# A change to a kernel

A Trainium2 kernel in Tile for eight cores. Each change is traced through the code before it is run; then its result is given, and at the end why.

## The inputs

From the reference program:

~~~python
D_MODEL = 1024
BATCH = 1
SEQ = 1024
DEPTH = 1
CHUNK = 128
PLE_DIM = 256
A_HEADS = 8
A_HEAD_DIM = 64
A_WIDTH = A_HEADS * A_HEAD_DIM
B_GROUPS = 4
B_GROUP_DIM = 128
B_WIDTH = B_GROUPS * B_GROUP_DIM
C_GROUPS = 8
C_GROUP_DIM = 64
C_WIDTH = C_GROUPS * C_GROUP_DIM
CONV_WIDTH = 31
N_BRANCHES = 3
LN_EPS = 1e-5
DEEPNORM_ALPHA = (2 * DEPTH) ** 0.25
DEEPNORM_BETA = (8 * DEPTH) ** -0.25
IN_SIZES = (A_WIDTH, A_WIDTH, A_WIDTH, B_WIDTH, B_WIDTH, C_WIDTH, C_WIDTH, C_WIDTH,
            N_BRANCHES * D_MODEL, D_MODEL)
IN_WIDTH = sum(IN_SIZES)
kernel_name = "hybrid_gmlp_fnet_conformer_deepnorm"
_first_inputs = setup_float32
_narrow_inputs = setup_float32
~~~

The reference program's inputs, by name, type and shape, before any split over the cores:

~~~text
x: bfloat16 [1, 1024, 1024]
p: bfloat16 [1, 1, 1024, 256]
w_in: bfloat16 [1, 1024, 8192]
b_in: bfloat16 [1, 8192]
a_ln_g: bfloat16 [1, 512]
a_ln_b: bfloat16 [1, 512]
a_ws: bfloat16 [1, 8, 128, 128]
a_bs: bfloat16 [1, 8, 128]
c_conv_w: bfloat16 [1, 31, 512]
c_conv_b: bfloat16 [1, 512]
c_ln_g: bfloat16 [1, 512]
c_ln_b: bfloat16 [1, 512]
w_pa: bfloat16 [1, 512, 1024]
w_pb: bfloat16 [1, 512, 1024]
w_pc: bfloat16 [1, 512, 1024]
w_out: bfloat16 [1, 1024, 1024]
b_out: bfloat16 [1, 1024]
w_ple: bfloat16 [1, 256, 1024]
ln_g: bfloat16 [1, 1024]
ln_b: bfloat16 [1, 1024]
~~~

## The kernel

This version passes the check below.

~~~python
import numpy as np
import ml_dtypes
from concourse import bass, mybir
from concourse.libnrt import PhysicalAddress, get_dma_mask_from_physical, logical_to_physical_core_id
BF = mybir.dt.bfloat16
F32 = mybir.dt.float32
AF = mybir.ActivationFunctionType
OP = mybir.AluOpType
EPS = 1e-5
ALPHA = 2.0 ** 0.25
GROUPS = [list(range(8))]
def input_shard_spec():
    c8 = ("core_a", "core_b", "hbm")
    return {
        "c_conv_w": (None, None, c8),
        "c_conv_b": (None, c8),
        "c_ln_g": (None, c8),
        "c_ln_b": (None, c8),
        "p": (None, None, ("core_a", "core_b"), None),
    }
def _dbg(nc, name, ap):
    pass
def _consts():
    bf = ml_dtypes.bfloat16
    k = np.zeros((128, 2048), np.float64)
    off = {}
    pos = 0
    def put(name, m):
        nonlocal pos
        k[: m.shape[0], pos : pos + m.shape[1]] = m
        off[name] = (pos, m.shape[0], m.shape[1])
        pos += m.shape[1]
    j = np.arange(128)
    row = 2 * (j % 64) + j // 64
    perm = np.zeros((128, 128))
    perm[row, j] = 1
    put("perm", perm)
    put("ident", np.eye(128))
    put("mask", np.tile(np.eye(64), (2, 1)))
    for ee in range(2):
        s = np.zeros((31, 34))
        for mi in range(34):
            t = 31 + ee - mi
            if 0 <= t < 31:
                s[t, mi] = 0.5
        put(f"tap{ee}", s)
    split = pos
    ang = 2 * np.pi * np.outer(j, j) / 128
    put("cs", np.concatenate([np.cos(ang), np.sin(ang)], 1) / np.sqrt(128))
    put("mean", np.kron(np.eye(2), np.full((64, 64), 1 / 64)))
    put("blk2", np.kron(np.eye(2), np.full((64, 1), 1 / 64)))
    put("ones", np.ones((1, 128)))
    dft = np.zeros((2, 128, 2306))
    m = np.arange(512).reshape(256, 2).T.reshape(512)
    cc, sc = np.cos(ang) / np.sqrt(128), np.sin(ang) / np.sqrt(128)
    for h in range(2):
        for ft in range(2):
            a = 2 * np.pi * (np.outer(128 * ft + row, 2 * m + h) % 1024) / 1024
            dft[h, :, 1024 * ft : 1024 * ft + 512] = np.cos(a) / 32
            dft[h, :, 1024 * ft + 512 : 1024 * ft + 1024] = -np.sin(a) / 32
        dft[h, :, 2048:2304] = np.concatenate([-sc, cc] if h else [cc, sc], 1)
        dft[h, :, 2304] = 1 - 2 * h
        dft[h, :, 2305] = 2 - 2 * h
    return k[:, :pos].astype(bf), off, split, dft.astype(bf)
def kernel(tc, ins, outs):
    nc = tc.nc
    kc, off, split, dftc = _consts()
    kc_d = nc.inline_tensor(kc, name="kconst")
    dft_d = nc.inline_tensor(dftc, name="dftconst")
    sel_d = nc.inline_tensor(np.kron(np.eye(8), np.ones((1, 64))).astype(ml_dtypes.bfloat16), name="selconst")
    x, w_in, b_in = ins["x"], ins["w_in"], ins["b_in"]
    recvU = nc.dram_tensor("recvU", [8 * 8192], BF, kind="Internal")
    recvC = nc.dram_tensor("recvC", [8 * 8192], BF, kind="Internal")
    pid = nc.sync.partition_id()
    g = pid // 2
    h = pid % 2
    pp = nc.gpsimd.partition_id()
    gp = pp // 2
    with tc.sbuf_pool(name="sb", bufs=1) as sb, tc.psum_pool(name="ps", bufs=8) as ps:
        ntile = [0]
        def T(shape, dt=BF, name=None, tag=None):
            ntile[0] += 1
            return sb.tile(shape, dt, name=name or f"t{ntile[0]}", **({"tag": tag} if tag else {}))
        def PS(shape=(128, 512), dt=F32):
            ntile[0] += 1
            return ps.tile(list(shape), dt, name=f"ps{ntile[0]}", tag="bank")
        kt_ = T([128, kc.shape[1] - split], name="kc")
        permt = T([128, split], name="permt")
        def K(name):
            o, r, w = off[name]
            if o < split:
                return permt[0:r, o : o + w]
            return kt_[0:r, o - split : o - split + w]
        warm = T([128, 1], F32, "warm")
        nc.vector.memset(warm[:], 0.0)
        nc.scalar.activation(warm[:], warm[:], AF.Gelu_apprx_tanh)
        hp = T([128, 528], name="hp")
        nc.vector.memset(hp[:], 0.0)
        mhalf = T([128, 8], F32, "mhalf")
        nc.vector.memset(mhalf[:], -0.5)
        wz = T([128, 512], name="wz")
        nc.vector.memset(wz[:], 0.0)
        wps_ = PS()
        for i in range(17):
            nc.tensor.matmul(wps_[:, 0:128], lhsT=wz[:, 0:128], rhs=wz[:, 0:128], start=(i == 0), stop=(i == 16))
        nc.tensor.matmul(wps_[:], lhsT=wz[:, 0:128], rhs=wz[:], start=True, stop=True)
        ld = nc.sync.dma_start
        sd = nc.gpsimd.dma_start
        b2 = b_in[0]
        b2v = b2.rearrange("(a b) -> a b", b=512)
        cw = T([31, 64], name="cw")
        sd(out=cw[:], in_=ins["c_conv_w"][0])
        bvB = T([128, 64], name="bvB")
        sd(out=bvB[:], in_=b2[bass.ds(pp * 64 + 512, 64)].unsqueeze(0).to_broadcast([128, 64]))
        brow = T([16, 2, 64], name="brow")
        for s in range(2):
            sd(out=brow[3 * s : 3 * s + 3, :, :],
               in_=b2v[5 * s : 5 * s + 3, bass.ds(pp * 64, 64)].unsqueeze(1).to_broadcast([3, 2, 64]))
        for i, nm in enumerate(("c_conv_b", "c_ln_g", "c_ln_b")):
            sd(out=brow[6 + i : 7 + i, :, :], in_=ins[nm][0:1, :].unsqueeze(1).to_broadcast([1, 2, 64]))
        sd(out=brow[9:11, :, :], in_=b2v[3:5, bass.ds(gp * 128, 128)].rearrange("a (e c) -> a e c", e=2))
        hp_ = pp % 2
        sgn = T([128, 2], name="sgn")
        sd(out=sgn[:], in_=dft_d[bass.ds(hp_, 1), :, 2304:2306].rearrange("a p n -> (a p) n"))
        mrow = T([12, 128], name="mrow")
        b3 = b2[4096:7168].rearrange("(i h t d) -> h i t d", i=3, h=2, t=4)
        for i in range(3):
            sd(out=mrow[4 * i : 4 * i + 4, :], in_=b3[bass.ds(hp_, 1), i].rearrange("a t d -> (a t) d"))
        plb = T([128, 512], name="plb")
        sd(out=plb[:], in_=b2[bass.ds(hp_ * 512 + 7168, 512)].unsqueeze(0).to_broadcast([128, 512]))
        abs_ = T([8, 128], name="abs")
        sd(out=abs_[:], in_=ins["a_bs"][0])
        selt = T([8, 512], name="selt")
        sd(out=selt[:], in_=sel_d[:, :])
        ld(out=permt[:], in_=kc_d[:, 0:split])
        xnt = [T([128, 2, 1024], name=f"xn{b}") for b in range(4)]
        xn = [xnt[b // 2][:, b % 2, :] for b in range(8)]
        rcv = [[xnt[2 * w + gr][:].rearrange("p a b -> p (a b)").rearrange("p (r c) -> p r c", r=4) for gr in range(2)] for w in range(2)]
        wv3 = w_in[0].rearrange("(kt k) n -> k kt n", k=128)
        segs = {}
        def seg(nm, o, stride):
            t = T([128, 8, stride], name=f"w_{nm}")
            ld(out=t[:], in_=wv3[:, :, bass.ds((pid if stride == 64 else g) * stride + o, stride)])
            segs[nm] = t
        after = {3: [("glu", 3072, 64), ("val", 2560, 64)], 5: [("v", 512, 64)], 7: [("u", 0, 64)]}
        for b in range(8):
            ld(out=xn[b], in_=x[0, 128 * b : 128 * b + 128, :])
            for a in after.get(b, ()):
                seg(*a)
        ld(out=kt_[:], in_=kc_d[:, split:])
        seg("bz", 1536, 128)
        seg("cg", 3584, 64)
        seg("ag", 1024, 64)
        dft = T([128, 2306], name="dft", tag="r8c")
        ld(out=dft[:], in_=dft_d[bass.ds(h, 1), :, :].rearrange("a p n -> (a p) n"))
        seg("bg", 2048, 128)
        wm = T([128, 8, 3, 512], name="wm")
        for i in range(3):
            ld(out=wm[:, :, i, :], in_=wv3[:, :, bass.ds(h * 512 + (4096 + 1024 * i), 512)])
        xT, banks, wconv, bias, sg = _front(tc, nc, T, PS, K, xn, segs, bvB, wps_, brow, cw, sgn)
        grecv = T([128, 12, 128], BF, "grecv")
        paW = T([128, 2, 512], BF, "paW")
        vn = T([128, 8, 64], name="vn")
        ybT = T([128, 8, 64], name="ybT")
        with tc.collective(replica_groups=GROUPS, sems=11,
                           shared_outs=[recvU[:], recvC[:], vn[:], ybT[:], grecv[:], paW[:], *[t[:] for t in xnt]]) as cc:
            _body(tc, nc, locals())
        orow = outs[0][0].rearrange("(r m w) (n c) -> w n m r c", r=8, w=2, n=2)
        for w in range(2):
            for gr in range(2):
                for n in range(2):
                    (ld if n or not w else nc.scalar.dma_start)(
                        out=orow[w, n, :, 4 * gr : 4 * gr + 4, :], in_=rcv[w][gr][64 * n : 64 * n + 64])
def _front(tc, nc, T, PS, K, xn, segs, bvB, vbank, brow, cw, sgn):
    V, PE, AC, PL = (_InOrder(tc, e) for e in (nc.vector, nc.tensor, nc.scalar, nc.gpsimd))
    mm = PE.matmul
    xT = T([128, 8, 8, 128], name="xT")
    banks = {nm: PS() for nm in ("glu", "val")}
    banks["v"] = vbank
    def proj(nm, half):
        p = banks[nm]
        for kt in range(8):
            for e in range(2):
                mm(p[64 * e : 64 * e + 64, 256 * half : 256 * half + 256], lhsT=segs[nm][:, kt, :],
                                 rhs=xT[:, kt, 4 * half : 4 * half + 4, 64 * e : 64 * e + 64],
                                 start=(kt == 0), stop=(kt == 7), tile_position=(0, 64 * e), skip_group_check=True)
    def projv(blocks):
        p = banks["v"]
        for s in blocks:
            for kt in range(8):
                mm(p[:, 64 * s : 64 * s + 64], lhsT=xT[:, kt, s, :], rhs=segs["v"][:, kt, :],
                                 start=False, stop=(kt == 7), skip_group_check=True)
    ident = K("ident")
    BGLU, BZ = 4, 9
    def conv_weights():
        wps = PS([128, 34])
        for e in range(2):
            mm(wps[64 * e : 64 * e + 64, :], lhsT=cw[:], rhs=K(f"tap{e}"), start=True, stop=True, tile_position=(0, 64 * e))
        wsh = T([128, 34], BF, "wsh")
        V.tensor_copy(wsh[:], wps[:])
        wconv = T([128, 17, 128], BF, "wconv")
        PL.tensor_tensor(wconv[:].rearrange("p d (e c) -> p (d e) c", e=2), K("mask").unsqueeze(1).to_broadcast([128, 34, 64]),
                         wsh[:].unsqueeze(2).to_broadcast([128, 34, 64]), OP.mult)
        return wconv
    def biases():
        bps = PS([128, 48], BF)
        PE.transpose(bps[:, 0:11], brow[0:11].rearrange("r e c -> r (e c)"), ident[0:11, 0:11])
        bias = T([128, 16], F32, "bias")
        V.tensor_copy(bias[:, 0:11], bps[:, 0:11])
        sg = T([128, 4], F32, "sg")
        V.tensor_copy(sg[:, 0:2], sgn[:])
        V.tensor_scalar(sg[:, 2:3], bias[:, BZ : BZ + 1], sg[:, 1:2], None, OP.mult)
        V.tensor_scalar(sg[:, 3:4], bias[:, BGLU : BGLU + 1], 0.5, None, OP.mult)
        return bias, sg
    for b in range(8):
        tp = PS([128, 8, 128], BF)
        for kt in range(8):
            PE.transpose(tp[:, kt, :], xn[b][:, 128 * kt : 128 * kt + 128], K("perm"))
        V.tensor_copy(xT[:, 0:5, b, :], tp[:, 0:5, :])
        AC.copy(xT[:, 5:8, b, :], tp[:, 5:8, :])
        if b == 0:
            wconv = conv_weights()
        if b == 3:
            V.tensor_copy(banks["v"][:].rearrange("p (s d) -> p s d", s=8), bvB[:].unsqueeze(1).to_broadcast([128, 8, 64]))
        if b == 3:
            proj("glu", 0)
            proj("val", 0)
        if b == 5:
            projv(range(2))
            bias, sg = biases()
    projv(range(2, 6))
    proj("glu", 1)
    proj("val", 1)
    projv(range(6, 8))
    return xT, banks, wconv, bias, sg
def _body(tc, nc, L):
    hp, mhalf = L["hp"], L["mhalf"]
    (T, PS, K, xn, segs, brow, bvrow, cw, dft, wm, mrow, plb, abs_, selt, grecv, paW, xnt, rcv, xT, h, ld, wv3, b2) = (
        L[n] for n in "T PS K xn segs brow bvB cw dft wm mrow plb abs_ selt grecv paW xnt rcv xT h ld wv3 b2".split())
    recvU, recvC, vn, ybT, cc, ins, pid = (L[n] for n in "recvU recvC vn ybT cc ins pid".split())
    x = ins["x"]
    ident, perm, ones = K("ident"), K("perm"), K("ones")
    V, PE, AC, PL = (_InOrder(tc, e) for e in (nc.vector, nc.tensor, nc.scalar, nc.gpsimd))
    mm = PE.matmul
    ld = _InOrder(tc, nc.sync).dma_start
    wp = {}
    def load_wp(nm, parts=(0, 1)):
        if parts[0] == 0:
            wp[nm] = T([128, 4, 2, 512], BF, nm, "r8c" if nm == "w_pa" else None)
        for i in parts:
            ld(out=wp[nm][:, :, i, :],
               in_=ins[nm][0].rearrange("(kt k) n -> k kt n", k=128)[:, :, bass.ds((512 - h * 512) if i else h * 512, 512)])
    BU, BG_, BVAL, BGLU, BCG, BCONV, BLG, BLB, BZ, BBG = 0, 2, 3, 4, 5, 6, 7, 8, 9, 10
    mb = T([128, 12], F32, "mb")
    wconv, bias, sg = L["wconv"], L["bias"], L["sg"]
    def bcol(i):
        return bias[:, i : i + 1]
    def proj64(nm):
        p = PS()
        for kt in range(8):
            for e in range(2):
                mm(p[64 * e : 64 * e + 64, :], lhsT=segs[nm][:, kt, :], rhs=xT[:, kt, :, 64 * e : 64 * e + 64],
                   start=(kt == 0), stop=(kt == 7), tile_position=(0, 64 * e))
        return p
    p_glu = L["banks"]["glu"]
    tgl = T([128, 512], BF, "tgl", "s1kb")
    AC.activation(tgl[:], p_glu[:], AF.Tanh, bias=sg[:, 3:4], scale=0.5)
    tgl1 = T([128, 512], BF, "tgl1", "s1k")
    V.tensor_scalar(tgl1[:], tgl[:], 1.0, None, OP.add)
    p_val = L["banks"]["val"]
    V.scalar_tensor_tensor(hp[:, 8:520], p_val[:], bcol(BVAL), tgl1[:], OP.add, OP.mult)
    p_v = L["banks"]["v"]
    vs = T([128, 8, 64], name="vs")
    AC.activation(vs[:].rearrange("p s d -> p (s d)"), p_v[:], AF.Gelu_apprx_tanh)
    pl = PL.dma_start
    pp, hp_ = L["pp"], L["hp_"]
    wple = T([128, 2, 512], BF, "wple")
    pl(out=wple[:], in_=ins["w_ple"][0].rearrange("(kt k) n -> k kt n", k=128)[:, :, bass.ds(hp_ * 512, 512)])
    ws = T([128, 8, 128], BF, "ws")
    pl(out=ws[:].rearrange("p a k -> p (a k)"), in_=ins["a_ws"][0].rearrange("h (q a) k -> (h q) (a k)", a=8))
    pn = T([128, 2, 256], BF, "pn")
    pl(out=pn[:, 0, :], in_=ins["p"][0, 0, bass.ds(hp_ * 128, 128), :])
    pl(out=pn[:, 1, :], in_=ins["p"][0, 0, bass.ds(128 - hp_ * 128, 128), :])
    xpm = T([128, 8, 4, 128], name="xpm", tag="r8a")
    for kt in range(0, 8, 2):
        tmpx = T([128, 2, 4, 128], BF, "tmpx", "tmpx")
        V.tensor_scalar(tmpx[:], xT[:, kt : kt + 2, 4:8, :], sg[:, 0:1], None, OP.mult)
        V.tensor_tensor(xpm[:, kt : kt + 2], xT[:, kt : kt + 2, 0:4, :], tmpx[:], OP.add)
    p_c = PS()
    for d in range(17):
        mm(p_c[:], lhsT=wconv[:, 16 - d], rhs=hp[:, d : d + 512], start=(d == 0), stop=(d == 16))
    hc = T([128, 512], BF, "hc", "s1kb")
    AC.activation(hc[:], p_c[:], AF.Identity, bias=bcol(BCONV))
    p_u = proj64("u")
    us = T([128, 512], name="us")
    AC.activation(us[:], p_u[:], AF.Gelu_apprx_tanh, bias=bcol(BU))
    p_m = PS()
    mm(p_m[:], lhsT=K("mean"), rhs=hc[:], start=True, stop=True)
    dd = T([128, 512], name="dd")
    V.tensor_tensor(dd[:], hc[:], p_m[:], OP.subtract)
    sq = T([128, 512], name="sq")
    V.tensor_tensor(sq[:], dd[:], dd[:], OP.mult)
    p_z = PS()
    for kt in range(8):
        mm(p_z[:], lhsT=segs["bz"][:, kt, :], rhs=xpm[:, kt].rearrange("k f q -> k (f q)"), start=(kt == 0), stop=(kt == 7))
    zT = T([128, 512], name="zT")
    AC.activation(zT[:], p_z[:], AF.Identity, bias=sg[:, 2:3])
    p_var = PS([128, 8])
    for m in range(4):
        mm(p_var[:, 2 * m : 2 * m + 2], lhsT=sq[:, 128 * m : 128 * m + 128], rhs=K("blk2"), start=True, stop=True, skip_group_check=True)
    ve = T([128, 8], F32, "ve")
    V.tensor_scalar(ve[:], p_var[:], EPS, None, OP.add)
    pv = nc.vector.partition_id()
    hv = pv % 2
    xpar = T([128, 8, 512], name="xpar")
    for kt in range(0, 8, 4):
        V.tensor_copy(xpar[:, kt : kt + 4].rearrange("k kt (s j) -> k (kt s) j", s=8),
                      xT[:, kt : kt + 4].rearrange("k kt s j -> k (kt s) j")[:, :, bass.ds(hv * 64, 64)])
    rs = T([128, 8], F32, "rs")
    rsi = PL.tensor_tensor(rs[:], ve[:], mhalf[:], OP.pow)
    with tc.issue_after(rsi.ins):
        cc.remote_dma_broadcast_einops(vn[:], vs[:], remote_sem=cc.sems[1], rearrange="R (e m) S d -> S (m e) R d", sizes={"e": 2})
    lnv = T([128, 2, 512], BF, "lnv")
    pl(out=lnv[:, 0, :], in_=ins["a_ln_g"][0:1, :].to_broadcast([128, 512]))
    pl(out=lnv[:, 1, :], in_=ins["a_ln_b"][0:1, :].to_broadcast([128, 512]))
    xo = T([128, 2, 512], BF, "xo")
    xrow = x[0].rearrange("(s m w) (n c) -> s n m w c", s=8, w=2, n=2)
    for n in range(2):
        pl(out=xo[64 * n : 64 * n + 64], in_=xrow[bass.ds(pp, 1), n].rearrange("a m w c -> (a m) w c"))
    vecs = T([128, 3, 512], BF, "vecs")
    for i, nm in enumerate(("b_out", "ln_g", "ln_b")):
        for n in range(2):
            pl(out=vecs[64 * n : 64 * n + 64, i, :], in_=ins[nm][0:1, 512 * n : 512 * n + 512].to_broadcast([64, 512]))
    rsb = T([128, 8, 64], name="rsb")
    V.tensor_copy(rsb[:], rs[:].unsqueeze(2).to_broadcast([128, 8, 64]))
    p_cg = proj64("cg")
    cgs = T([128, 512], name="cgs")
    AC.activation(cgs[:], p_cg[:], AF.Silu, bias=bcol(BCG))
    p_pq = [PS(), PS()]
    for i, tab in enumerate((K("cs"), dft[:, 2048:2304])):
        for f in range(2):
            mm(p_pq[i][:, 256 * f : 256 * f + 256], lhsT=zT[:, 128 * (2 * i + f) : 128 * (2 * i + f) + 128], rhs=tab, start=True, stop=True, skip_group_check=True)
    pqB = T([128, 512], BF, "pqB")
    AC.copy(pqB[:], p_pq[1][:])
    pq = T([128, 2, 512], name="pq")
    V.tensor_tensor(pq[:, 0, :], p_pq[0][:], pqB[:], OP.add)
    V.tensor_tensor(pq[:, 1, :], p_pq[0][:], pqB[:], OP.subtract)
    p_r = PS()
    for m in range(4):
        mm(p_r[:, 128 * m : 128 * m + 128], lhsT=rsb[:, 2 * m : 2 * m + 2, :].rearrange("p a b -> p (a b)"), rhs=ident, start=True, stop=True, skip_group_check=True)
    nd = T([128, 512], BF, "nd", "s1k")
    V.tensor_tensor(nd[:], dd[:], p_r[:], OP.mult)
    sc = T([128, 512], name="sc")
    AC.activation(sc[:], nd[:], AF.Silu, bias=bcol(BLB), scale=bcol(BLG))
    yc = T([128, 512], name="yc")
    V.tensor_tensor(yc[:], sc[:],
                    cgs[:], OP.mult)
    xp2 = T([128, 8, 2, 2, 64], name="xp2")
    xTk = xT[:].rearrange("k kt s j -> k kt (s j)")
    pq_ = (pv // 2) * 2 + (1 - hv)
    for w in range(2):
        V.tensor_copy(xp2[:, :, w, 0, :], xTk[:, :, bass.ds(pv * 128 + 64 * w, 64)])
        V.tensor_copy(xp2[:, :, w, 1, :], xTk[:, :, bass.ds(pq_ * 128 + 64 * w, 64)])
    p_ag = proj64("ag")
    ags = T([128, 512], name="ags")
    AC.activation(ags[:], p_ag[:], AF.Silu, bias=bcol(BG_))
    ug = T([128, 512], name="ug")
    V.tensor_tensor(ug[:], us[:],
                    ags[:], OP.mult)
    p_y = PS()
    for mp in range(2):
        for f in range(2):
            for t in range(2):
                mm(p_y[:, 256 * mp : 256 * mp + 256], lhsT=pq[:, mp, 256 * f + 128 * t : 256 * f + 128 * t + 128],
                   rhs=dft[:, 1024 * f + 512 * t + 256 * mp : 1024 * f + 512 * t + 256 * mp + 256],
                   start=(f == 0 and t == 0), stop=(f == 1 and t == 1), skip_group_check=True)
    p_bg = PS()
    for kt in range(8):
        mm(p_bg[:], lhsT=segs["bg"][:, kt, :], rhs=xpar[:, kt, :], start=(kt == 0), stop=(kt == 7))
    bgs = T([128, 512], name="bgs")
    AC.activation(bgs[:], p_bg[:], AF.Silu, bias=bcol(BBG))
    yb = T([128, 512], name="yb")
    V.tensor_tensor(yb[:].rearrange("p (mi mp) -> p mp mi", mp=2), p_y[:].rearrange("p (mp mi) -> p mp mi", mp=2),
                    bgs[:].rearrange("p (mi mp) -> p mp mi", mp=2), OP.mult)
    blocks = "R (e d) S m -> S (R d e m)"
    ycf, ugf, ybf = (t[:].rearrange("p (s m) -> p s m", s=8) for t in (yc, ug, yb))
    rC, rU = (t[:].rearrange("(i r d j) -> r d i j", i=4, r=2, d=64) for t in (recvC, recvU))
    ugT = T([128, 4, 128], name="ugT")
    ycT = T([128, 4, 128], name="ycT")
    cc.remote_dma_broadcast_einops(recvC[:], ycf, remote_sem=cc.sems[0], rearrange=blocks, sizes={"e": 2})
    cc.remote_dma_broadcast_einops(recvU[:], ugf, remote_sem=cc.sems[10], rearrange=blocks, sizes={"e": 2})
    cc.remote_dma_broadcast_einops(ybT[:], ybf, remote_sem=cc.sems[2], rearrange="R f S j -> S f R j")
    cc.wait_inc(cc.sems[1], 16, acquire=[vn[:]])
    cc.wait_inc(cc.sems[0], 16, acquire=[recvC[:]])
    cc.wait_inc(cc.sems[10], 16, acquire=[recvU[:]])
    cc.wait_inc(cc.sems[2], 16, acquire=[ybT[:]])
    wpl = T([128, 8, 512], BF, "wpl", "r8a")
    ld(out=wpl[:], in_=wv3[:, :, bass.ds(h * 512 + 7168, 512)])
    load_wp("w_pc")
    for r in range(2):
        ld(out=ycT[64 * r : 64 * r + 64], in_=rC[r])
        ld(out=ugT[64 * r : 64 * r + 64], in_=rU[r])
    load_wp("w_pb")
    load_wp("w_pa")
    _dbg(nc, "yc", ycf)
    _dbg(nc, "yb", ybf)
    _dbg(nc, "ug", ugf)
    _dbg(nc, "vs", vs[:])
    V.tensor_copy(p_bg[:], plb[:])
    V.tensor_copy(p_ag[:], plb[:])
    pairm = T([128, 128], F32, "pairm")
    one_eps = T([1, 130], F32, "one_eps")
    V.memset(one_eps[:, 0:128], 1.0)
    V.memset(one_eps[:, 128:129], 0.0)
    V.memset(one_eps[:, 129:130], EPS)
    V.tensor_scalar(pairm[:].rearrange("p (n m) -> p n m", n=2), K("mask").unsqueeze(1).to_broadcast([128, 2, 64]), 1 / 1024, None, OP.mult)
    wsT = T([128, 8, 128], BF, "wsT")
    pw = PS([128, 8, 128], BF)
    for hh in range(8):
        PE.transpose(pw[:, hh, :], ws[:, hh, :], ident)
    for e in range(2):
        V.tensor_copy(wsT[:].rearrange("k h (e q a) -> k e h q a", e=2, a=4)[:, e],
                      pw[:].rearrange("k (a e) (h q) -> k e h q a", e=2, h=8)[:, e])
    bps2 = PS([128, 16], BF)
    PE.transpose(bps2[:, 0:12], mrow[:], ident[0:12, 0:12])
    V.tensor_scalar(mb[:], bps2[:, 0:12], 0.5, None, OP.mult)
    gt = T([128, 12, 128], name="gt")
    gsend = T([128, 12, 128], name="gsend")
    res = T([128, 2, 512], F32, "res")
    for w in range(2):
        V.scalar_tensor_tensor(res[:, w, :], xo[:, w, :], ALPHA, vecs[:, 0, :], OP.mult, OP.add)
    pt = PS([128, 2, 2, 128], BF)
    for s in range(2):
        for i in range(2):
            PE.transpose(pt[:, s, i, :], pn[:, s, 128 * i : 128 * i + 128], perm)
    pT = T([128, 2, 2, 2, 64], name="pT")
    for w in range(2):
        for s in range(2):
            V.tensor_scalar(pT[:, w, :, s, :], pt[:, s, :, 64 * w : 64 * w + 64], 0.5, None, OP.mult)
    for grp in range(6):
        p = PS()
        for i in range(2):
            t = 2 * grp + i
            for kt in range(8):
                mm(p[:, 256 * i : 256 * i + 256], lhsT=wm[:, kt, t // 4, 128 * (t % 4) : 128 * (t % 4) + 128],
                   rhs=xp2[:, kt].rearrange("k w s m -> k (w s m)"), start=(kt == 0), stop=(kt == 7), skip_group_check=True)
        for i in range(2):
            t = 2 * grp + i
            pw_ = p[:, 256 * i : 256 * i + 256].rearrange("p (w s m) -> p s w m", w=2, s=2)
            AC.activation(gt[:, t, :].rearrange("p (w m) -> p w m", w=2), pw_[:, 0], AF.Tanh, bias=mb[:, t : t + 1], scale=0.5)
            last_gate = AC.activation(gsend[:, t, :].rearrange("p (w m) -> p w m", w=2), pw_[:, 1], AF.Tanh, bias=mb[:, t : t + 1], scale=0.5)
    vf = vn[:].rearrange("p r d -> p (r d)")
    st = T([128, 6], F32, "st")
    V.bn_stats(st[:], vf)
    ag2 = T([128, 2], F32, "ag2")
    V.bn_aggr(ag2[:], st[:])
    v1 = T([128, 1], F32, "v1")
    V.tensor_scalar(v1[:], ag2[:, 1:2], EPS, None, OP.add)
    rv = T([128, 1], F32, "rv")
    rvi = PL.tensor_tensor(rv[:], v1[:], mhalf[:, 0:1], OP.pow)
    va = T([128, 512], BF, "va", "s1k")
    V.tensor_scalar(va[:], vf, ag2[:, 0:1], rv[:], OP.subtract, OP.mult)
    V.tensor_tensor(va[:], va[:], lnv[:, 0, :], OP.mult)
    V.tensor_tensor(va[:], va[:], lnv[:, 1, :], OP.add)
    with tc.issue_after(rvi.ins):
        for tgt, arm in _arms(tc, 1):
            cc.remote_dma(grecv[:], gsend[:], remote_sem=cc.sems[3], **tgt)
    tpl = T([128, 512], name="tpl")
    psend = T([128, 2, 512], name="psend")
    def ple(w):
        p = (p_bg, p_ag)[w]
        for kt in range(8):
            mm(p[:], lhsT=xp2[:, kt, w].rearrange("k s m -> k (s m)"), rhs=wpl[:, kt, :], start=False, stop=(kt == 7), skip_group_check=True)
        act = AC.activation(tpl[:], p[:], AF.Tanh, scale=0.5)
        p2 = PS()
        for kt in range(2):
            mm(p2[:], lhsT=pT[:, w, kt].rearrange("p s m -> p (s m)"), rhs=wple[:, kt, :], start=(kt == 0), stop=(kt == 1))
        return act, V.scalar_tensor_tensor(psend[:, w, :], tpl[:], 1.0, p2[:], OP.add, OP.mult)
    def ple_send(w):
        for tgt, arm in _arms(tc, 1):
            par = arm.logical % 2
            dst = paW[64 * par : 64 * par + 64, w, :]
            cc.remote_dma(dst, psend[64:128, w, :], remote_sem=cc.sems[4 + w], **tgt)
            nc.gpsimd.dma_start(out=dst, in_=psend[0:64, w, :])
    first_ple, _ = ple(0)
    with tc.issue_after(rvi.ins):
        ple_send(0)
    cc.wait_inc(cc.sems[3], NENG, acquire=[grecv[:]])
    cc.wait_inc(cc.sems[4], NENG, acquire=[paW[:, 0, :]])
    wo = T([128, 8, 1024], BF, "wo")
    wos = ins["w_out"][0].rearrange("(hh kt k) n -> k hh kt n", k=128, hh=2)
    for i, hh in enumerate((h, 1 - h)):
        d = ld(out=wo[:, 4 * i : 4 * i + 4, :], in_=wos[:, bass.ds(hh, 1)].rearrange("k a kt n -> k (a kt) n"))
        if i:
            tc.add_manual_dep(d.ins, first_ple.ins.name, mybir.DependencyInfo(mybir.DependencyClass.Sync, mybir.DependencyReason.DATA))
    yaT = T([128, 4, 128], name="yaT")
    p_x = PS()
    absj = abs_[:].rearrange("h (m e) -> h e m", e=2)
    for i in range(4):
        mm(p_x[:, 128 * i : 128 * i + 128], lhsT=selt[:, 128 * i : 128 * i + 128], rhs=absj, start=True, stop=False, skip_group_check=True)
        for r in range(2):
            hd = 2 * i + r
            mm(p_x[64 * r : 64 * r + 64, 128 * i : 128 * i + 128], lhsT=va[:, 64 * hd : 64 * hd + 64], rhs=wsT[:, hd, :],
               start=False, stop=True, tile_position=(0, 64 * r), skip_group_check=True)
    V.tensor_tensor(yaT[:].rearrange("p i j -> p (i j)"), p_x[:], ugT[:].rearrange("p i j -> p (i j)"), OP.mult)
    PL.tensor_tensor(res[:, 0, :], paW[:, 0, :], res[:, 0, :], OP.add)
    mg = T([128, 8, 128], name="mg")
    moving = {
        "w_pc": lambda kt, w: ycT[:, kt, 64 * w : 64 * w + 64],
        "w_pb": lambda kt, w: ybT[:, 2 * kt + w, :],
        "w_pa": lambda kt, w: yaT[:, kt, 64 * w : 64 * w + 64],
    }
    def merged(w, *halves):
        for hf in halves or (0, 1):
            msl = mg[:, 4 * hf : 4 * hf + 4, 64 * w : 64 * w + 64]
            for bi, (nm, gi) in enumerate((("w_pc", 2), ("w_pb", 1), ("w_pa", 0))):
                p = PS([128, 4, 64])
                for i in range(4):
                    for kt in range(4):
                        mm(p[:, i, :], lhsT=wp[nm][:, kt, hf, 128 * i : 128 * i + 128], rhs=moving[nm](kt, w),
                           start=(kt == 0), stop=(kt == 3), skip_group_check=True)
                gsl = (gt, grecv)[hf][:, 4 * gi : 4 * gi + 4, 64 * w : 64 * w + 64]
                if bi == 0:
                    V.scalar_tensor_tensor(msl, gsl, 1.0, p[:], OP.add, OP.mult)
                else:
                    tm = T([128, 4, 64], BF, name=f"tm{w}{hf}{bi}", tag=f"tm{bi}")
                    V.scalar_tensor_tensor(tm[:], gsl, 1.0, p[:], OP.add, OP.mult)
                    V.tensor_tensor(msl, msl, tm[:], OP.add)
    def out_mm(w):
        bank = PS()
        for kt in range(8):
            for n in range(2):
                mm(bank[64 * n : 64 * n + 64, :], lhsT=mg[:, kt, 64 * w : 64 * w + 64], rhs=wo[:, kt, 512 * n : 512 * n + 512],
                   start=(kt == 0), stop=(kt == 7), tile_position=(0, 64 * n))
        return bank
    def stats(w, bank):
        fin = T([128, 512], F32, f"fin{w}")
        acc = T([128, 2], F32, f"acc{w}")
        V.scalar_tensor_tensor(fin[:], bank[:], 0.5, res[:, w, :], OP.mult, OP.add, accum_out=acc[:, 0:1])
        AC.activation(tpl[:], fin[:], AF.Square, accum_out=acc[:, 1:2])
        return fin, acc
    def pair_mean(acc):
        p_s = PS([128, 2])
        mm(p_s[:], lhsT=one_eps[:, 0:128], rhs=one_eps[:, 128:130], start=True, stop=False)
        mm(p_s[:], lhsT=pairm[:], rhs=acc[:], start=False, stop=True)
        return p_s
    def rstd(w, p_s):
        mv = T([128, 2], F32, f"mv{w}")
        V.tensor_scalar(mv[:, 0:1], p_s[:, 0:1], -1.0, None, OP.mult)
        V.scalar_tensor_tensor(mv[:, 1:2], mv[:, 0:1], mv[:, 0:1], p_s[:, 1:2], OP.mult, OP.subtract, reverse1=True)
        return mv, PL.tensor_tensor(mv[:, 1:2], mv[:, 1:2], mhalf[:, 0:1], OP.pow)
    def send_out(w, after):
        with tc.issue_after(after.ins):
            for tgt, arm in _arms(tc, None):
                r = arm.logical % 8
                inbound = tgt.pop("inbound")
                if r:
                    cc.remote_dma(rcv[w][r // 4][:, r % 4, :], rcv[w][0][:, 0, :], remote_sem=cc.sems[6 + 2 * w + r // 4], **tgt)
                else:
                    for gr, lo in ((0, 1), (1, 0)):
                        cc.wait_inc(cc.sems[6 + 2 * w + gr], sum(inbound[4 * gr + lo : 4 * gr + 4]), acquire=[rcv[w][gr][:, lo:4, :]])
    merged(0)
    ple(1)
    bank0 = out_mm(0)
    fin0, acc0 = stats(0, bank0)
    with tc.issue_after(rvi.ins):
        ple_send(1)
    cc.wait_inc(cc.sems[5], NENG, acquire=[paW[:, 1, :]])
    resi = PL.tensor_tensor(res[:, 1, :], paW[:, 1, :], res[:, 1, :], OP.add)
    merged(1, 0)
    mv0, _ = rstd(0, pair_mean(acc0))
    nb0 = T([128, 1], F32, "nb0")
    nb0i = PL.tensor_tensor(nb0[:], mv0[:, 0:1], mv0[:, 1:2], OP.mult)
    n0 = T([128, 512], BF, "n0")
    AC.activation(n0[:], fin0[:], AF.Identity, bias=nb0[:], scale=mv0[:, 1:2])
    merged(1, 1)
    V.tensor_tensor(n0[:], n0[:], vecs[:, 1, :], OP.mult)
    V.tensor_tensor(rcv[0][0][:, 0, :], n0[:], vecs[:, 2, :], OP.add)
    send_out(0, nb0i)
    bank1 = out_mm(1)
    fin1, acc1 = stats(1, bank1)
    mv1, pow1 = rstd(1, pair_mean(acc1))
    V.scalar_tensor_tensor(fin1[:], fin1[:], mv1[:, 0:1], vecs[:, 1, :], OP.add, OP.mult)
    V.scalar_tensor_tensor(rcv[1][0][:, 0, :], fin1[:], mv1[:, 1:2], vecs[:, 2, :], OP.mult, OP.add)
    send_out(1, pow1)
NENG = 16
class _InOrder:
    def __init__(self, tc, engine):
        self.tc, self.engine, self.last = tc, engine, None
    def __getattr__(self, name):
        call = getattr(self.engine, name)
        def traced(*args, **kwargs):
            ins = self.tc.keep_in_program_order(call(*args, **kwargs))
            if self.last is not None:
                self.tc.add_manual_dep(ins.ins, self.last, mybir.DependencyInfo(mybir.DependencyClass.NoSync, mybir.DependencyReason.DATA))
            self.last = ins.ins.name
            return ins
        return traced
def _arms(tc, xor):
    for arm in tc.SwitchCoreId([mybir.EngineType.Pool], n=128):
        r = arm.logical % 8
        phys = [logical_to_physical_core_id(arm.logical - r + i, node_id_4=arm.node_id_4, trn_type="TRN2") for i in range(8)]
        to = 0 if xor is None else r ^ xor
        pa = PhysicalAddress.from_phys(phys[to], node_id=arm.node_id_4)
        tgt = dict(pid=pa.pnc, routing_id=pa.rid, dma_engine_mask=get_dma_mask_from_physical(arm.pa.phys, phys[to]))
        if xor is None:
            tgt["inbound"] = [get_dma_mask_from_physical(s, phys[0]).bit_count() for s in phys]
        else:
            assert tgt["dma_engine_mask"].bit_count() == NENG
        yield tgt, arm
~~~

## The check

Each version is built for the chip and then run in the instruction-level simulator with its race detector on. The run must end, and the outputs must be finite and agree with the reference within bounds. A version can fail by a data race, a semaphore race, a deadlock, NaN or inf, wrong values, a read of memory that it has not written, or a refusal by the build. The simulator fills memory that was never written with NaN and refuses most reads of bytes that still belong to an earlier tile. Tile gives a tile its slot at its first write; tiles of one tag take their slots in the order in which the code first writes them, while other ready work may be reordered; a deadlock over slots is found when the kernel is built. The race detector takes semaphore waits and drains, with what follows from them, as order. Queue order serves between TensorE's matmuls and transposes, except in the row-tile case below; on another engine it does not order a compute instruction's write after an earlier compute instruction's read, whatever the distance. It also counts as data races, when nothing orders them, two engines on one PSUM bank and 32-partition quadrant, reads included; two matmuls from different row tiles of one tiling mode into one bank and quadrant; and two Pool instructions in which different Q7 cores both read or both write the same 16 partitions, the cores being counted from each operand's start partition. A wait on an engine's compute instruction covers its earlier compute instructions. Most reads of SBUF or PSUM bytes last written under another tensor's name are refused, padding included.

## Change 1, to the kernel above

~~~diff
--- before.py
+++ after.py
@@ -104,66 +104,82 @@
         for i in range(17):
             nc.tensor.matmul(wps_[:, 0:128], lhsT=wz[:, 0:128], rhs=wz[:, 0:128], start=(i == 0), stop=(i == 16))
         nc.tensor.matmul(wps_[:], lhsT=wz[:, 0:128], rhs=wz[:], start=True, stop=True)
-        ld = nc.sync.dma_start
-        sd = nc.gpsimd.dma_start
-        b2 = b_in[0]
-        b2v = b2.rearrange("(a b) -> a b", b=512)
-        cw = T([31, 64], name="cw")
-        sd(out=cw[:], in_=ins["c_conv_w"][0])
-        bvB = T([128, 64], name="bvB")
-        sd(out=bvB[:], in_=b2[bass.ds(pp * 64 + 512, 64)].unsqueeze(0).to_broadcast([128, 64]))
-        brow = T([16, 2, 64], name="brow")
-        for s in range(2):
-            sd(out=brow[3 * s : 3 * s + 3, :, :],
-               in_=b2v[5 * s : 5 * s + 3, bass.ds(pp * 64, 64)].unsqueeze(1).to_broadcast([3, 2, 64]))
-        for i, nm in enumerate(("c_conv_b", "c_ln_g", "c_ln_b")):
-            sd(out=brow[6 + i : 7 + i, :, :], in_=ins[nm][0:1, :].unsqueeze(1).to_broadcast([1, 2, 64]))
-        sd(out=brow[9:11, :, :], in_=b2v[3:5, bass.ds(gp * 128, 128)].rearrange("a (e c) -> a e c", e=2))
-        hp_ = pp % 2
-        sgn = T([128, 2], name="sgn")
-        sd(out=sgn[:], in_=dft_d[bass.ds(hp_, 1), :, 2304:2306].rearrange("a p n -> (a p) n"))
-        mrow = T([12, 128], name="mrow")
-        b3 = b2[4096:7168].rearrange("(i h t d) -> h i t d", i=3, h=2, t=4)
-        for i in range(3):
-            sd(out=mrow[4 * i : 4 * i + 4, :], in_=b3[bass.ds(hp_, 1), i].rearrange("a t d -> (a t) d"))
-        plb = T([128, 512], name="plb")
-        sd(out=plb[:], in_=b2[bass.ds(hp_ * 512 + 7168, 512)].unsqueeze(0).to_broadcast([128, 512]))
-        abs_ = T([8, 128], name="abs")
-        sd(out=abs_[:], in_=ins["a_bs"][0])
-        selt = T([8, 512], name="selt")
-        sd(out=selt[:], in_=sel_d[:, :])
-        ld(out=permt[:], in_=kc_d[:, 0:split])
-        xnt = [T([128, 2, 1024], name=f"xn{b}") for b in range(4)]
-        xn = [xnt[b // 2][:, b % 2, :] for b in range(8)]
-        rcv = [[xnt[2 * w + gr][:].rearrange("p a b -> p (a b)").rearrange("p (r c) -> p r c", r=4) for gr in range(2)] for w in range(2)]
-        wv3 = w_in[0].rearrange("(kt k) n -> k kt n", k=128)
-        segs = {}
-        def seg(nm, o, stride):
-            t = T([128, 8, stride], name=f"w_{nm}")
-            ld(out=t[:], in_=wv3[:, :, bass.ds((pid if stride == 64 else g) * stride + o, stride)])
-            segs[nm] = t
-        after = {3: [("glu", 3072, 64), ("val", 2560, 64)], 5: [("v", 512, 64)], 7: [("u", 0, 64)]}
-        for b in range(8):
-            ld(out=xn[b], in_=x[0, 128 * b : 128 * b + 128, :])
-            for a in after.get(b, ()):
-                seg(*a)
-        ld(out=kt_[:], in_=kc_d[:, split:])
-        seg("bz", 1536, 128)
-        seg("cg", 3584, 64)
-        seg("ag", 1024, 64)
-        dft = T([128, 2306], name="dft", tag="r8c")
-        ld(out=dft[:], in_=dft_d[bass.ds(h, 1), :, :].rearrange("a p n -> (a p) n"))
-        seg("bg", 2048, 128)
-        wm = T([128, 8, 3, 512], name="wm")
-        for i in range(3):
-            ld(out=wm[:, :, i, :], in_=wv3[:, :, bass.ds(h * 512 + (4096 + 1024 * i), 512)])
-        xT, banks, wconv, bias, sg = _front(tc, nc, T, PS, K, xn, segs, bvB, wps_, brow, cw, sgn)
+        xT = T([128, 8, 8, 128], name="xT")
+        xnt = [T([128, 2048], name=f"land{b}") for b in range(4)]
+        rcv = [[xnt[2 * w + gr][:].rearrange("p (r c) -> p r c", r=4) for gr in range(2)] for w in range(2)]
         grecv = T([128, 12, 128], BF, "grecv")
         paW = T([128, 2, 512], BF, "paW")
         vn = T([128, 8, 64], name="vn")
         ybT = T([128, 8, 64], name="ybT")
-        with tc.collective(replica_groups=GROUPS, sems=11,
-                           shared_outs=[recvU[:], recvC[:], vn[:], ybT[:], grecv[:], paW[:], *[t[:] for t in xnt]]) as cc:
+        with tc.collective(replica_groups=GROUPS, sems=11 + len(CHUNKS),
+                           shared_outs=[xT[:], recvU[:], recvC[:], vn[:], ybT[:], grecv[:], paW[:], *[t[:] for t in xnt]]) as cc:
+            ld = _InOrder(tc, nc.sync).dma_start
+            sd = _InOrder(tc, nc.gpsimd).dma_start
+            ld(out=permt[:, 0:128], in_=kc_d[:, 0:128])
+            xown = T([128, 1024], name="xown", tag="r2a")
+            for i in range(2):
+                ld(out=xown[:, 512 * i : 512 * i + 512], in_=x[0, bass.ds(pid * 128, 128), 512 * i : 512 * i + 512])
+            wv3 = w_in[0].rearrange("(kt k) n -> k kt n", k=128)
+            segs = {}
+            def seg(nm, o, stride):
+                t = T([128, 8, stride], name=f"w_{nm}")
+                segs[nm] = t
+                return ld(out=t[:], in_=wv3[:, :, bass.ds((pid if stride == 64 else g) * stride + o, stride)])
+            for a in (("glu", 3072, 64), ("val", 2560, 64), ("u", 0, 64), ("v", 512, 64)):
+                seg(*a)
+            ld(out=permt[:, 128:split], in_=kc_d[:, 128:split])
+            b2 = b_in[0]
+            b2v = b2.rearrange("(a b) -> a b", b=512)
+            cw = T([31, 64], name="cw")
+            sd(out=cw[:], in_=ins["c_conv_w"][0])
+            bvB = T([128, 64], name="bvB")
+            sd(out=bvB[:], in_=b2[bass.ds(pp * 64 + 512, 64)].unsqueeze(0).to_broadcast([128, 64]))
+            brow = T([16, 2, 64], name="brow")
+            for s in range(2):
+                last = sd(out=brow[3 * s : 3 * s + 3, :, :],
+                          in_=b2v[5 * s : 5 * s + 3, bass.ds(pp * 64, 64)].unsqueeze(1).to_broadcast([3, 2, 64]))
+            hp_ = pp % 2
+            V, PE, AC = (_InOrder(tc, e) for e in (nc.vector, nc.tensor, nc.scalar))
+            tp = PS([128, 8, 128], BF)
+            for kt in range(8):
+                PE.transpose(tp[:, kt, :], xown[:, 128 * kt : 128 * kt + 128], K("perm"))
+            xl = T([128, 8, 128], name="xl", tag="r2b")
+            for i, (lo, hi) in enumerate(CHUNKS):
+                (AC.copy if i == 2 else V.tensor_copy)(xl[:, lo:hi, :], tp[:, lo:hi, :])
+            with tc.issue_after(last.ins):
+                for i, (lo, hi) in enumerate(CHUNKS):
+                    sent = cc.remote_dma_broadcast_einops(xT[:, lo:hi], xl[:, lo:hi], remote_sem=cc.sems[11 + i], repeat="R p k j -> S p k R j")
+            mark = T([1, 1], F32, "mark")
+            marked = _InOrder(tc, nc.gpsimd).memset(mark[:], 0.0)
+            for i, (lo, hi) in enumerate(CHUNKS):
+                cc.wait_inc(cc.sems[11 + i], 16, acquire=[xT[:, lo:hi]])
+            for i, nm in enumerate(("c_conv_b", "c_ln_g", "c_ln_b")):
+                sd(out=brow[6 + i : 7 + i, :, :], in_=ins[nm][0:1, :].unsqueeze(1).to_broadcast([1, 2, 64]))
+            sd(out=brow[9:11, :, :], in_=b2v[3:5, bass.ds(gp * 128, 128)].rearrange("a (e c) -> a e c", e=2))
+            sgn = T([128, 2], name="sgn")
+            sd(out=sgn[:], in_=dft_d[bass.ds(hp_, 1), :, 2304:2306].rearrange("a p n -> (a p) n"))
+            d = ld(out=kt_[:], in_=kc_d[:, split:])
+            tc.add_manual_dep(d.ins, marked.ins.name, mybir.DependencyInfo(mybir.DependencyClass.Sync, mybir.DependencyReason.DATA))
+            seg("bz", 1536, 128)
+            seg("cg", 3584, 64)
+            seg("ag", 1024, 64)
+            dft = T([128, 2306], name="dft", tag="r8c")
+            ld(out=dft[:], in_=dft_d[bass.ds(h, 1), :, :].rearrange("a p n -> (a p) n"))
+            seg("bg", 2048, 128)
+            wm = T([128, 8, 3, 512], name="wm")
+            for i in range(3):
+                ld(out=wm[:, :, i, :], in_=wv3[:, :, bass.ds(h * 512 + (4096 + 1024 * i), 512)])
+            banks, wconv, bias, sg = _front(tc, nc, T, PS, K, xT, segs, bvB, wps_, wz, brow, cw, sgn)
+            mrow = T([12, 128], name="mrow")
+            b3 = b2[4096:7168].rearrange("(i h t d) -> h i t d", i=3, h=2, t=4)
+            for i in range(3):
+                sd(out=mrow[4 * i : 4 * i + 4, :], in_=b3[bass.ds(hp_, 1), i].rearrange("a t d -> (a t) d"))
+            plb = T([128, 512], name="plb")
+            sd(out=plb[:], in_=b2[bass.ds(hp_ * 512 + 7168, 512)].unsqueeze(0).to_broadcast([128, 512]))
+            abs_ = T([8, 128], name="abs")
+            sd(out=abs_[:], in_=ins["a_bs"][0])
+            selt = T([8, 512], name="selt")
+            sd(out=selt[:], in_=sel_d[:, :])
             _body(tc, nc, locals())
         orow = outs[0][0].rearrange("(r m w) (n c) -> w n m r c", r=8, w=2, n=2)
         for w in range(2):
@@ -171,25 +187,20 @@
                 for n in range(2):
                     (ld if n or not w else nc.scalar.dma_start)(
                         out=orow[w, n, :, 4 * gr : 4 * gr + 4, :], in_=rcv[w][gr][64 * n : 64 * n + 64])
-def _front(tc, nc, T, PS, K, xn, segs, bvB, vbank, brow, cw, sgn):
+CHUNKS = ((0, 1), (1, 2), (2, 4), (4, 6), (6, 8))
+def _front(tc, nc, T, PS, K, xT, segs, bvB, vbank, wz, brow, cw, sgn):
     V, PE, AC, PL = (_InOrder(tc, e) for e in (nc.vector, nc.tensor, nc.scalar, nc.gpsimd))
     mm = PE.matmul
-    xT = T([128, 8, 8, 128], name="xT")
-    banks = {nm: PS() for nm in ("glu", "val")}
+    banks = {nm: PS() for nm in ("glu", "val", "u")}
     banks["v"] = vbank
-    def proj(nm, half):
-        p = banks[nm]
-        for kt in range(8):
-            for e in range(2):
-                mm(p[64 * e : 64 * e + 64, 256 * half : 256 * half + 256], lhsT=segs[nm][:, kt, :],
-                                 rhs=xT[:, kt, 4 * half : 4 * half + 4, 64 * e : 64 * e + 64],
-                                 start=(kt == 0), stop=(kt == 7), tile_position=(0, 64 * e), skip_group_check=True)
-    def projv(blocks):
-        p = banks["v"]
-        for s in blocks:
-            for kt in range(8):
-                mm(p[:, 64 * s : 64 * s + 64], lhsT=xT[:, kt, s, :], rhs=segs["v"][:, kt, :],
-                                 start=False, stop=(kt == 7), skip_group_check=True)
+    def proj(nm, kt):
+        for e in range(2):
+            mm(banks[nm][64 * e : 64 * e + 64, :], lhsT=segs[nm][:, kt, :], rhs=xT[:, kt, :, 64 * e : 64 * e + 64],
+               start=(kt == 0), stop=(kt == 7), tile_position=(0, 64 * e), skip_group_check=True)
+    def projv(kt):
+        for s in range(8):
+            mm(vbank[:, 64 * s : 64 * s + 64], lhsT=xT[:, kt, s, :], rhs=segs["v"][:, kt, :],
+               start=False, stop=(kt == 7), skip_group_check=True)
     ident = K("ident")
     BGLU, BZ = 4, 9
     def conv_weights():
@@ -212,37 +223,28 @@
         V.tensor_scalar(sg[:, 2:3], bias[:, BZ : BZ + 1], sg[:, 1:2], None, OP.mult)
         V.tensor_scalar(sg[:, 3:4], bias[:, BGLU : BGLU + 1], 0.5, None, OP.mult)
         return bias, sg
-    for b in range(8):
-        tp = PS([128, 8, 128], BF)
-        for kt in range(8):
-            PE.transpose(tp[:, kt, :], xn[b][:, 128 * kt : 128 * kt + 128], K("perm"))
-        V.tensor_copy(xT[:, 0:5, b, :], tp[:, 0:5, :])
-        AC.copy(xT[:, 5:8, b, :], tp[:, 5:8, :])
-        if b == 0:
-            wconv = conv_weights()
-        if b == 3:
-            V.tensor_copy(banks["v"][:].rearrange("p (s d) -> p s d", s=8), bvB[:].unsqueeze(1).to_broadcast([128, 8, 64]))
-        if b == 3:
-            proj("glu", 0)
-            proj("val", 0)
-        if b == 5:
-            projv(range(2))
+    scratch = PS()
+    for i in range(WARM):
+        mm(scratch[:, 0:128], lhsT=wz[:, 0:128], rhs=wz[:, 0:128], start=(i == 0), stop=(i == WARM - 1))
+    wconv = conv_weights()
+    V.tensor_copy(vbank[:].rearrange("p (s d) -> p s d", s=8), bvB[:].unsqueeze(1).to_broadcast([128, 8, 64]))
+    for lo, hi in CHUNKS:
+        if lo == 4:
             bias, sg = biases()
-    projv(range(2, 6))
-    proj("glu", 1)
-    proj("val", 1)
-    projv(range(6, 8))
-    return xT, banks, wconv, bias, sg
+        for nms in (("glu", "val"), ("u", "v")):
+            for kt in range(lo, hi):
+                for nm in nms:
+                    projv(kt) if nm == "v" else proj(nm, kt)
+    return banks, wconv, bias, sg
 def _body(tc, nc, L):
     hp, mhalf = L["hp"], L["mhalf"]
-    (T, PS, K, xn, segs, brow, bvrow, cw, dft, wm, mrow, plb, abs_, selt, grecv, paW, xnt, rcv, xT, h, ld, wv3, b2) = (
-        L[n] for n in "T PS K xn segs brow bvB cw dft wm mrow plb abs_ selt grecv paW xnt rcv xT h ld wv3 b2".split())
+    (T, PS, K, segs, brow, bvrow, cw, dft, wm, mrow, plb, abs_, selt, grecv, paW, xnt, rcv, xT, h, ld, wv3, b2) = (
+        L[n] for n in "T PS K segs brow bvB cw dft wm mrow plb abs_ selt grecv paW xnt rcv xT h ld wv3 b2".split())
     recvU, recvC, vn, ybT, cc, ins, pid = (L[n] for n in "recvU recvC vn ybT cc ins pid".split())
     x = ins["x"]
     ident, perm, ones = K("ident"), K("perm"), K("ones")
     V, PE, AC, PL = (_InOrder(tc, e) for e in (nc.vector, nc.tensor, nc.scalar, nc.gpsimd))
     mm = PE.matmul
-    ld = _InOrder(tc, nc.sync).dma_start
     wp = {}
     def load_wp(nm, parts=(0, 1)):
         if parts[0] == 0:
@@ -291,7 +293,7 @@
         mm(p_c[:], lhsT=wconv[:, 16 - d], rhs=hp[:, d : d + 512], start=(d == 0), stop=(d == 16))
     hc = T([128, 512], BF, "hc", "s1kb")
     AC.activation(hc[:], p_c[:], AF.Identity, bias=bcol(BCONV))
-    p_u = proj64("u")
+    p_u = L["banks"]["u"]
     us = T([128, 512], name="us")
     AC.activation(us[:], p_u[:], AF.Gelu_apprx_tanh, bias=bcol(BU))
     p_m = PS()
@@ -466,7 +468,7 @@
         for tgt, arm in _arms(tc, 1):
             cc.remote_dma(grecv[:], gsend[:], remote_sem=cc.sems[3], **tgt)
     tpl = T([128, 512], name="tpl")
-    psend = T([128, 2, 512], name="psend")
+    psend = T([128, 2, 512], name="psend", tag="r2a")
     def ple(w):
         p = (p_bg, p_ag)[w]
         for kt in range(8):
@@ -534,7 +536,7 @@
                    start=(kt == 0), stop=(kt == 7), tile_position=(0, 64 * n))
         return bank
     def stats(w, bank):
-        fin = T([128, 512], F32, f"fin{w}")
+        fin = T([128, 512], F32, f"fin{w}", None if w else "r2b")
         acc = T([128, 2], F32, f"acc{w}")
         V.scalar_tensor_tensor(fin[:], bank[:], 0.5, res[:, w, :], OP.mult, OP.add, accum_out=acc[:, 0:1])
         AC.activation(tpl[:], fin[:], AF.Square, accum_out=acc[:, 1:2])
@@ -584,6 +586,7 @@
     V.scalar_tensor_tensor(rcv[1][0][:, 0, :], fin1[:], mv1[:, 1:2], vecs[:, 2, :], OP.mult, OP.add)
     send_out(1, pow1)
 NENG = 16
+WARM = 40
 class _InOrder:
     def __init__(self, tc, engine):
         self.tc, self.engine, self.last = tc, engine, None
~~~

### Trace

1. Hunks in order.
 - Head of `kernel`: the eight `xn` loads go. `xT` and four `land` tiles are made, and the collective opens earlier with 11+5 semaphores and `xT[:]` in `shared_outs`.
 - `xown` (tag r2a) is loaded and transposed into `tp`, copied to `xl` (r2b), and broadcast in five `CHUNKS` to `xT` on sems 11..15. `mark` is added, and loads are reordered.
 - `_front`: no transposes of `xn`; `proj` and `projv` run per kt; bank `u` and `scratch` are new.
 - `_body`: `ld` comes from the caller; `p_u` is `banks["u"]`; `psend` takes tag r2a and `fin0` tag r2b.
 - `WARM = 40`.

2. Own block. `xown` holds rows `pid*128` to `pid*128+127`, loaded in halves 0:512 and 512:1024. `PE.transpose(tp[:, kt, :], ...)` for kt = 0..7 fills 8·128·2 = 2048 B, one bank. `K("perm")` is columns 0:128 of `permt`, and exactly those are loaded first by `permt[:, 0:128]`; `ident`, `mask` and the taps come from 128:split, loaded before any reader in the text. Both are covered by Tile's own dependencies.

3. Copies to `xl`: chunks 0:1, 1:2, 4:6 and 6:8 go to VectorE, and 2:4 to ScalarE. Could ScalarE and VectorE meet in the `tp` bank? The Trainium skill's PSUM page counts read against read as a collision, but Tile serialises same-bank pairs of two engines within one tensor, and `tp` is one tensor. Writes land in SBUF bf16, so no narrow PSUM write arises.

4. Broadcast shapes. Chunk 0 sends [128,1,128] to `xT[:, 0:1]` = [128,1,8,128], with R landing on the s axis, and chunk 4 sends [128,2,128]. Core R's block is rows 128R onward, as `xT[:, kt, b, :]` was for b = R. The meaning of `repeat=` is not in the printed lines. Each chunk has its own semaphore, 11+0 to 11+4, and 16 are allocated, indices 0..15. Every wait is for 16, the count used by the `vn` broadcast. One broadcast per semaphore means no foreign increment can fill a wait.

5. Could the cores wait on each other? On Pool, the five sends follow `last`, then `mark`, then the five waits. A send needs `xl`, which needs `tp`, which needs `xown`; none needs an arrival of `xT` data. `kt_` waits for `marked`, which depends on no receive. Every core sends before it waits, so no cycle forms.

6. PSUM slots in first-write order: `wps_` 1, `tp` 2, `scratch` 3, conv `wps` 4, `glu` 5, `val` 6, `u` 7, `bps` 8 (at lo == 4). The ninth is `p_c`; by then `tp`, `scratch` and the conv bank are free to release, their last accessors all being earlier. `glu`, `val`, `u` and `v` are read by early `_body` instructions. No slot deadlock.

7. Accumulation. `glu`, `val` and `u` start at kt 0 and stop at kt 7, and halves e = 0 and 1 write partitions 0:64 and 64:128, which are separate quadrants. `glu` and `val`, which interleave, sit in different banks, and so do `u` and `v`. For `v`, the 512-column warm-up with `start=True` sets the bits over the bank, VectorE then writes the bias, and `projv` with `start=False` adds to it; for kt 0, 3 and 7 all eight s columns are added once each. The sums are those of the earlier kernel.

8. Tags. r2a: `xown` 2048 B, then `psend` 2·512·2 = 2048 B. r2b: `xl` 2048 B, then `fin0` 512·4 = 2048 B. Is `xl` still being sent when `fin0` is written? `fin0` follows `out_mm(0)`, which reads `ybT`-derived data from all peers; each peer issued that broadcast after its Pool waits for `xT`, so the sends had landed. The growth in SBUF is `mark` alone.

9. Names. `_body` takes from `locals()` `banks`, `wconv`, `bias`, `sg`, `pp`, `hp_`, `ld`, `wv3`, `b2`, `mrow`, `plb`, `abs_`, `selt`; all are assigned before the call. `xn` is dropped from both lists. `mb` and `p_bg` still read filled tiles.

10. The landing tiles. Who writes `land0..3` before `in_=rcv[w][gr][64 * n : 64 * n + 64]`? The local write is only `rcv[0][0][:, 0, :]` and `rcv[1][0][:, 0, :]`. The remote writes go through `_arms(tc, None)`, with `to = 0`: every core r = 1..7 writes slot r%4 of tile r//4 on core 0. On core 0, gr 0 gets slots 1..3 and gr 1 slots 0..3, each awaited in the `else` branch. Core 0 is complete.

11. On cores 1..7, `r` is nonzero, the wait branch is not taken, and nobody sends to them. Only slot 0 of gr 0 is written; slots 1..3 of gr 0 and all of gr 1 are not. The output stores stand outside any core switch and run on every core. For core 3, w = 0, gr = 1, the store reads [64, 4, 512] of `land1`, in which no byte was ever written.

12. Was this so before? The removed line `ld(out=xn[b], in_=x[0, 128 * b : 128 * b + 128, :])` filled all four `xnt` tiles on every core, so the same stores on cores 1..7 copied stale but written x values. That fill is gone and nothing replaces it: no memset of a `land` tile is printed. `grecv`, `paW`, `vn` and `ybT` also have no full local fill, but each is filled on all cores by the pair exchange or by a broadcast.

13. Weighing. The transfers, banks, semaphores and slots close. What stands is the store in step 11, certain on every schedule on seven cores: it reads NaN-filled memory that was never written. Core 0's result appears right, so a check that looks only at core 0 and lets a DMA carry unwritten bytes would pass; the printed lines do not show this. By the stated rule the forecast is a read of never-written memory at the final stores.

Verdict before the run: it reads memory that it has not written, or goes out of bounds (chance of passing: 42 in 100).

### Result

The version read memory that it had not written, or went out of bounds.

~~~text
concourse.bass_interp.WorkerFailure: Worker process crashed during simulation: 2 (exit code 1)
Worker 2 raised RuntimeError: Attempt to read data for sbuf tensor land0_135 (id: 13) accessed memory that's partially uninitialized
~~~

## Trying a fix

Steps 10 to 12 found this. On worker 2, `land0_135` is `rcv[0][0]`: only slot 0 of its four is written, hence "partially uninitialized". A repair must fill all four `land` tiles before the collective opens; filled inside it, core 0 could overwrite arriving rows.

~~~diff
--- before.py
+++ after.py
@@ -107,4 +107,6 @@
         xT = T([128, 8, 8, 128], name="xT")
         xnt = [T([128, 2048], name=f"land{b}") for b in range(4)]
+        for t in xnt:
+            nc.vector.memset(t[:], 0.0)
         rcv = [[xnt[2 * w + gr][:].rearrange("p (r c) -> p r c", r=4) for gr in range(2)] for w in range(2)]
         grecv = T([128, 12, 128], BF, "grecv")
~~~

Four memsets cover all 2048 columns on 128 partitions, so every store reads written bytes. They stand before the collective, where the old kernel filled its landing tiles, so peers' writes should come later. No tile or semaphore is added. Remaining risks are a race hidden behind the crash, perhaps in reusing `xl` or `xown` after their last reads, and the early handshake. The crash came at the final stores, which favours a pass. Chance of passing: 84 in 100.

The patched version passed the check.

The run confirms that filling the four `land` tiles before the collective ends the refused read, and no race hidden behind the crash showed. It does not show a cure of results: by the code the memsets leave core 0's values unchanged, and cores 1 to 7 store zeros in unused slots, so the memsets mainly quiet the check. They put four VectorE writes ahead of the transfers. The words "A repair must fill all four `land` tiles" are too strong: making the final stores on core 0 alone would also remove the refused read, though that was not tried. The patched version was not run on a chip.

## Why change 1 failed

The rule that decides is the check's own: most reads of memory before it is written are refused, and a store on a core whose result is not wanted is no exception. Before the change, the `xn` loads protected these stores on every core.

The added `nc.vector.memset(t[:], 0.0)` writes all bytes first. For cores 1 to 7 it only silences the check, since the outputs there were never the result. On a chip the store would copy leftover SBUF bytes on those cores and core 0 would be right by the code; not run.

The trace in hindsight. Steps 10 to 12 decided it. Step 11 took `land1` as its example, while the message names a tile that is partly written; on cores 1 to 7 both hold bytes that nothing wrote.

Step 5 is false in two phrases, though its finding that no cycle forms holds: "On Pool, the five sends follow `last`, then `mark`, then the five waits" and "Every core sends before it waits". `cc.wait_inc` executes nothing on Pool by default; later accesses of `xT` wait for the count. Step 8 leans on the same words, "after its Pool waits for `xT`"; the true link is that each peer's projections read `xT`. Its "`ybT`-derived data from all peers" is also inexact: with w = 0 `ybT[:, 2 * kt + w, :]` takes only the slots of cores 0, 2, 4 and 6, though a read of `ybT` waits for the whole count of 16, to which all eight senders add.

The failing run settles the doubt in step 13 whether a store may carry unwritten bytes on other cores: it may not. The patched version passed, so nothing else in the change broke the check.

To carry over. When a change gives a receive buffer fresh memory in place of a reused, fully loaded tile, check on every core, not only the receiving one, that each byte a later store or other read takes has been written.
